# A change to a kernel

A Trainium2 kernel in raw Bass. Each change is traced through the code before it is run; then its result is given, and at the end why.

## The inputs

From the reference program:

~~~python
D_MODEL = 1024
BATCH = 1
SEQ = 128
DEPTH = 2
DEC_BATCH = 1
DEC_SEQ = 512
PAST_LEN = 128
GRID_W = 64
EPS = 1e-6
F_MIN = 1e-20
CHUNK = 64
H_A = 8
DK_A = 128
DV_A = D_MODEL // H_A
F_A = H_A * DK_A
DVT_A = H_A * DV_A
HGRN_IN = F_A + DVT_A + F_A + F_A + DVT_A
H_B = 4
DK_B = D_MODEL // 2 // H_B
DV_B = D_MODEL // H_B
KT_B = H_B * DK_B
DVT_B = H_B * DV_B
QKV_B = 2 * KT_B + DVT_B
GLA_RANK = 16
GATE_NORM = 16.0
CONV_K = 3
GLA_IN = QKV_B + DVT_B + 2 * GLA_RANK
P_HEADS = 8
N_KEYS = 128
N_EXPERTS = N_KEYS * N_KEYS
P_TOPK = 16
P_QDIM = 256
P_HALF = P_QDIM // 2
PEER_CHUNK = 128
N_A = (DEPTH + 1) // 2
N_B = DEPTH // 2
kernel_name = "hybrid_hgrn2_gla_peer_diffusion_step"
f32 = jnp.float32
_drawn_inputs = setup_inputs
def setup_inputs(seed: int = 0) -> dict:
    key = jax.random.key(seed)
    ks = jax.random.split(key, 26)
    nrm = lambda k, shape, s: jax.random.normal(k, shape, jnp.float32) * s
    return {
        "x_prompt": nrm(ks[0], (BATCH, SEQ, D_MODEL), 1.0),
        "x_sample": nrm(ks[1], (DEC_BATCH, DEC_SEQ, D_MODEL), 1.0),
        "state_hgrn": nrm(ks[2], (DEC_BATCH, N_A, 2, H_A, DK_A, DV_A), 0.5),
        "state_gla": nrm(ks[3], (DEC_BATCH, N_B, 2, H_B, DK_B, DV_B), 1.0),
        "c": nrm(ks[4], (DEC_BATCH, D_MODEL), 1.0),
        "c_ctx": nrm(ks[5], (D_MODEL,), 1.0),
        "ada_w": nrm(ks[6], (DEPTH, D_MODEL, 6 * D_MODEL), 0.5 * D_MODEL ** -0.5),
        "ada_b": nrm(ks[7], (DEPTH, 6 * D_MODEL), 0.02),
        "norm1_w": 1.0 + nrm(ks[8], (DEPTH, D_MODEL), 0.02),
        "norm2_w": 1.0 + nrm(ks[9], (DEPTH, D_MODEL), 0.02),
        "final_norm_w": 1.0 + nrm(ks[10], (D_MODEL,), 0.02),
        "hgrn_w_in": nrm(ks[11], (N_A, D_MODEL, HGRN_IN), D_MODEL ** -0.5),
        "hgrn_lb": nrm(ks[12], (N_A, 2, F_A), 0.5),
        "hgrn_gnorm_w": 1.0 + nrm(ks[13], (N_A, DV_A), 0.02),
        "hgrn_w_out": nrm(ks[14], (N_A, DVT_A, D_MODEL), DVT_A ** -0.5),
        "gla_w_in": nrm(ks[15], (N_B, D_MODEL, GLA_IN), D_MODEL ** -0.5),
        "gla_conv_w": nrm(ks[16], (N_B, CONV_K, CONV_K, QKV_B), 1.0 / CONV_K),
        "gla_w_gate": nrm(ks[17], (N_B, 2, GLA_RANK, KT_B), GLA_RANK ** -0.5),
        "gla_b_gate": nrm(ks[18], (N_B, 2, KT_B), 0.1),
        "gla_gnorm_w": 1.0 + nrm(ks[19], (N_B, DV_B), 0.02),
        "gla_w_out": nrm(ks[20], (N_B, DVT_B, D_MODEL), DVT_B ** -0.5),
        "peer_w_q": nrm(ks[21], (DEPTH, D_MODEL, P_HEADS * P_QDIM), D_MODEL ** -0.5),
        "peer_keys": nrm(ks[22], (DEPTH, P_HEADS, 2, N_KEYS, P_HALF), P_HALF ** -0.5),
        "peer_u": nrm(ks[23], (DEPTH, N_EXPERTS, D_MODEL), D_MODEL ** -0.5),
        "peer_v": nrm(ks[24], (DEPTH, N_EXPERTS, D_MODEL), 0.5),
    }
def setup_inputs(seed=0):
    import zlib
    import numpy as np
    out = dict(_drawn_inputs(seed))
    spreads = {}
    factors = {'state_hgrn': 8.0,
     'state_gla': 5.08,
     'norm2_w': 3.202,
     'final_norm_w': 2.923,
     'hgrn_gnorm_w': 5.205,
     'gla_gnorm_w': 8.0}
    for name, (base, spread) in spreads.items():
        noise = np.random.default_rng([zlib.crc32(name.encode()), seed]).standard_normal(out[name].shape)
        drawn = base * np.exp(spread * noise) if base else spread * noise
        out[name] = __import__('jax').numpy.asarray(drawn.astype(out[name].dtype))
    for name, factor in factors.items():
        out[name] = (out[name] * factor).astype(out[name].dtype)
    return out
~~~

## The kernel

This version passes the check below. Parts that the changes do not touch are left out, as marked.

~~~python
import numpy as np
from contextlib import ExitStack
import concourse.bass as bass
from concourse import mybir
F32 = mybir.dt.float32
F32R = mybir.dt.float32r
BF16 = mybir.dt.bfloat16
U32 = mybir.dt.uint32
U16 = mybir.dt.uint16
I32 = mybir.dt.int32
ALU = mybir.AluOpType
ACT = mybir.ActivationFunctionType
AX = mybir.AxisListType
P = 128
D = 1024
DC = D // P
TS, TC = 512, 128
T = TS + TC
NT = T // P
# ... lines 20 to 22 left out
EPS = 1e-6
# ... lines 24 to 35 left out
RING = 8
VEC = {}
# ... lines 38 to 47 left out
def alone(eng, passed):
    eng.sem_inc(passed, 1)
def halves():
    return [(0, slice(0, HALF)), (1, slice(HALF, T))]
def parts():
    return [(0, slice(0, TS)), (1, slice(TS, T))]
class Mixer:
    def __init__(self, kind):
        self.gla = kind == "gla"
        self.heads = 4 if self.gla else 8
        self.dv = D // self.heads
# ... lines 59 to 127 left out
def setup(nc, a, c, x_sp, x_saved):
# ... lines 129 to 132 left out
    with ExitStack() as s:
# ... lines 134 to 151 left out
        sq = [sb(f"sq{i}", [P, T]) for i in range(2)]
# ... lines 153 to 157 left out
        ada_mm, row_out, row_turned, mod_done, iot, sig, rows_z, squared, gathered = (sem(n) for n in
# ... lines 159 to 180 left out
        def _(pool):
# ... lines 182 to 199 left out
            for k in range(1, DC):
                pool.wait_ge(squared, k + 1)
# ... lines 202 to 222 left out
        def _(dve):
# ... lines 224 to 263 left out
            NCB = NB // P
            def add_bias(n):
                l, at = n // NBL, n % NBL * NCB
                bias = c["vec"][:, VEC["ada_b"] + 48 * l + at:VEC["ada_b"] + 48 * l + at + NCB]
                dve.wait_ge(row_turned, n + 1)
                nc.vector.tensor_tensor(c["mod"][:, l, at:at + NCB, :], pc[n % 2][:, :, :],
                                        bias.unsqueeze(2).to_broadcast([P, NCB, 2]), ALU.add).then_inc(mod_done, 1)
# ... lines 271 to 283 left out
        def _(act):
# ... lines 285 to 297 left out
            def square(k):
                if k >= 3:
                    act.wait_ge(gathered, k - 2)
                act.activation(sq[k % 2][:, :] if k else c["acc"][:, :], xT[:, k, :], ACT.Square).then_inc(squared, 1)
# ... lines 302 to 319 left out
                    last = nc.tensor.transpose(pt[g % 2][:, 0, :], rows[:, g, :], c["ident"][:, :])
# ... lines 321 to 352 left out
class Norm:
# ... lines 354 to 356 left out
        self.spread = [spread_s[:, t, :] for t in range(NT - 1)] + [spread_c]
        self.by = [spread_s.rearrange("p t n -> p (t n)"), spread_c]
        self.w0 = VEC["norm2" if which else "norm1"] + 8 * layer
        self.sh, self.sc = 24 * which, 24 * which + 8
        self.inv = c["inv"][:, 0:NT]
        self.summed, self.inverted, self.rooted, self.spread_done, self.y_done, self.hi_done, self.lo_done = (
            sem(n) for n in ("n_summed", "n_inverted", "n_rooted", "n_spread_done", "n_y_done", "n_hi_done",
                             "n_lo_done"))
    def tensor(self, pe):
# ... lines 366 to 369 left out
        last.then_inc(self.summed, 1)
        pe.wait_ge(self.rooted, 1)
        for t in range(NT):
            last = nc.tensor.matmul(self.spread[t], self.inv[:, t:t + 1].to_broadcast([P, P]), c["ident"][:, :],
                                    start=True, stop=True)
        last.then_inc(self.spread_done, 1)
    def root(self, act):
        act.wait_ge(self.inverted, 1)
        act.activation(self.inv, self.inv, ACT.Sqrt).then_inc(self.rooted, 1)
    def high(self, act, k):
        act.wait_ge(self.y_done, k + 1)
        for v, cols in parts():
            last = act.activation(self.h_hi[:, k, cols], self.y[k % 3][:, cols], ACT.Identity,
                                  bias=self.c["mod"][:, self.layer, self.sh + k, v:v + 1])
        last.then_inc(self.hi_done, 1)
    def vector(self, dve):
        nc, c = self.nc, self.c
        dve.wait_ge(self.summed, 1)
# ... lines 388 to 390 left out
        dve.drain().then_inc(self.inverted, 1)
# ... lines 392 to 418 left out
        for i, cols in halves():
# ... lines 420 to 430 left out
def mixer(nc, a, c, mx, h_hi, h_lo, weights, out, layer, x_saved):
    oT = c["x"]
    NV, DV, NCH, TURNS, H = mx.nv, mx.dv, mx.nch, mx.turns, mx.heads
    w_in = a["gla_w_in" if mx.gla else "hgrn_w_in"][0].rearrange("(k p) n -> p k n", p=P)
    s0 = a["state_gla" if mx.gla else "state_hgrn"][0, 0]
    s_new = out[3 if mx.gla else 2][0, 0]
    w_out = a["gla_w_out" if mx.gla else "hgrn_w_out"][0].rearrange("(k p) n -> p k n", p=P)
    gw = VEC["gla_g" if mx.gla else "hgrn_g"]
    w_raw, w_hi, w_lo = weights
    L, E = len(mx.late), len(mx.early)
    KEY_TURNS = [(g, [(g + n, d, t) for n, (d, t) in enumerate(tiles)]) for g, tiles in (
        (0, [(0, 0), (0, 1), (0, 2), (0, 3)]), (4, [(0, 4), (1, 0), (1, 1), (1, 2)]), (8, [(1, 3), (1, 4)]))]
    VALUES = NT * NV
    VALUE_TURNS = [list(range(n, min(n + 4, VALUES))) for n in range(0, VALUES, 4)]
    NG = len(KEY_TURNS) + len(VALUE_TURNS)
    KVR = 4 // NV
    WITH_STATE = [(0, 0), (0, 1), (0, 2), (0, 4), (1, 3), (1, 2), (1, 1), (1, 4)]
    tag = "gla" if mx.gla else "hgrn"
    UNIT_G = 1.0 / 16.0 if mx.gla else 1.0
    STEPS = [1, 2, 4, 8, 16, 32, 64]
    FINE_AT = [5 * P + n * NF * FINE for n in range(2)] + [8 * P + n * NF * FINE for n in range(3)]
    with ExitStack() as s:
        sb = lambda n, sh, dt=F32: s.enter_context(nc.sbuf_tensor(f"{n}_{tag}", sh, dt))
        sem = stage_semaphores(nc, s, f"_{tag}")
        ps = lambda n, sh: s.enter_context(nc.psum_tensor(f"{n}_{tag}", sh, F32))
        zc = sb("zc", [P, 2, T])
        k2 = sb("k2", [P, 2, T]) if mx.gla else None
# ... lines 458 to 461 left out
        v = sb("v", [P, NV, T])
        og = sb("og", [P, NV, T])
# ... lines 464 to 467 left out
        S = sb("S", [P, 2, NT, DV])
        pp = [ps(f"pp{i}", [P, 512]) for i in range(2)]
        pS = ps("pS", [P, 12 * P])
        pT = ps("pT", [P, 4, P])
        pX = ps("pX", [P, 4, P])
        pO = ps("pO", [P, 4, P])
# ... lines 474 to 484 stand in the diff
        kept = [sem(f"kept{d}") for d in range(2)]
        w_loaded = [sem(f"w_loaded{i}") for i in range(2)]
        if mx.gla:
            wg = sb("wg", [P, 2, P])
            lowT = sb("lowT", [P, T])
            wg_in, wg_zero, conv_done, v_ready, sig_done, kd_done, ln_done, logs_done = (sem(n) for n in (
                "wg_in", "wg_zero", "conv_done", "v_ready", "sig_done", "kd_done", "ln_done", "logs_done"))
        block = s.enter_context(nc.Block())
# ... lines 493 to 499 stand in the diff
        per_buf = [len([j for j in range(NCH) if j % 2 == b]) for b in range(2)]
        early_buf = [len([j for j in range(L, NCH) if j % 2 == b]) for b in range(2)]
        ODD = NCH % 2
# ... lines 503 to 505 left out
        def column(h, j):
            _, col0, step = mx.chunks[j]
            return h * step + (col0 + (step if j >= L else 0))
# ... lines 509 to 514 left out
        def w_out_made(b):
            return (H - 1) * NCH + (PRE + E + L + b + 1)
        def w_out_loaded(b):
            return loaded_value(H - 1, L - 2 + b) + 16
        def turn_of(j):
            return j
        def halves_done(h, turn, i):
            return h * (2 * TURNS) + (2 * (PRE + TURNS - L + turn) + i + 1)
        def before(h, j):
            if j >= 2 and not (isinstance(h, int) and h == -1 and j - 2 < L):
                return 0, j - 2
            if isinstance(h, int) and h == -1:
# ... lines 527 to 564 left out
        def out_slot(t):
            if t < 3:
                return (pO, pX, pT)[t][:, 0:NV, :]
            first = (0, 8 * P)[t - 3]
            return pS[:, first:first + NV * P].rearrange("p (v t) -> p v t", t=P)
        def tap_ap(h, y, x, tap0):
            n = 3 * y + x
            first = (VEC["conv"] + 16 * n if n < 8 else VEC["conv8"]) + tap0[0]
            return c["vec"][:, bass.ds(h * tap0[1] + first, 1)]
        @block.sync
        def _(sp):
# ... lines 576 to 585 left out
            def head(h, final):
                sp.wait_ge(o_done, h * NT + 1)
                alone(sp, sp_passed)
                sp.wait_ge(s_out, h * 32 + 32)
                sp.dma_start(S[:, 0, 0, :], s0[0][bass.ds(h, 1)].rearrange("o p v -> p (o v)")).then_inc(s_in, 16)
                sp.dma_start(S[:, 1, 3, :], s0[1][bass.ds(h, 1)].rearrange("o p v -> p (o v)")).then_inc(s_in, 16)
# ... lines 592 to 598 left out
                if final:
                    for b in range(2):
                        sp.wait_ge(*lo_done(h, L - 2 + b))
# ... lines 602 to 606 left out
                for d in range(2):
                    sp.dma_start(s_new[d][bass.ds(h, 1)].rearrange("o p v -> p (o v)"), S[:, d, 4, :]) \
                        .then_inc(s_out, 16)
            sp.sem_inc(s_out, 32)
# ... lines 611 to 621 left out
            sp.wait_ge(s_out, 32 * H + 32)
        @block.gpsimd
        def _(pool):
            def lo(h, j):
                pool.wait_ge(w_hi_done, chunks_done(h, j))
                b = j % 2
                pool.tensor_tensor(w_lo[b][:, :, :], w_raw[b][:, :, :], w_hi[b][:, :, :].bitcast(F32),
                                   ALU.subtract).then_inc(lo_done(h, j)[0], 1)
            def head(h, final):
                for n in range(NV):
                    pool.wait_ge(gate_in, h * NV + (n + 1))
                    pool.tensor_tensor(og[:, n, :], og[:, n, :], sig_og, ALU.mult).then_inc(gate_done, 1)
# ... lines 634 to 658 left out
        def _(act):
# ... lines 660 to 672 left out
            def copy(dst, turn, h, func=ACT.Copy, bias=None, which=BOTH):
                for i in which:
                    cols = halves()[i][1]
# ... lines 676 to 679 left out
                    act.activation(dst[:, cols], pp[i][:, 0:HALF], func, **kw).then_inc(copied, 1)
            def value_chunk(h, n, which=BOTH):
                for i in which:
                    cols = halves()[i][1]
# ... lines 684 to 686 left out
                    act.activation(zc[:, n, cols], pp[i][:, 0:HALF], ACT.Copy).then_inc(copied, 1)
# ... lines 688 to 701 left out
            def decays(h):
# ... lines 703 to 713 left out
                act.activation(zc[:, 1, :], zc[:, 0, :], ACT.Sigmoid).then_inc(q_sig_done, 1)
                act.drain()
                alone(act, act_passed)
                for d in range(2):
                    oml, lb = (c[n][:, bass.ds(h + 8 * d, 1)] for n in ("oml", "lb"))
                    act.activation(f2[:, d, :], g2[:, d, :], ACT.Identity, scale=oml, bias=lb)
                act.drain().then_inc(f_ready, 1)
                for d in range(2):
                    act.activation(run[:, 1 + 2 * d, :], run[:, 1 + 2 * d, :], ACT.Identity,
                                   scale=c["oml"][:, bass.ds(h + 8 * d, 1)])
                act.drain().then_inc(qk_ready, 1)
            def decay_exp(h):
                act.wait_ge(logs_done, h + 1)
                act.activation(f2[:, :, :], g2[:, :, :], ACT.Exp, scale=UNIT_G).then_inc(f_ready, 1)
# ... lines 728 to 732 left out
            def turned_copies(h, g0, groups):
                for i, (first, n) in enumerate(groups):
                    g = g0 + i
                    act.wait_ge(turned, h * NG + (g + 1))
                    act.activation(tt[:, first:first + n, :], turned_bank(g)[:, 0:n, :], ACT.Copy).then_inc(turned_out, 1)
            def turned_keys(h):
                turned_copies(h, 0, [(first, len(tiles)) for first, tiles in KEY_TURNS])
            def turned_values(h):
                turned_copies(h, len(KEY_TURNS), [(10 + tiles[0], len(tiles)) for tiles in VALUE_TURNS])
            def output_gates(h, n, final, which=BOTH):
                if 0 in which:
                    if n:
                        act.wait_ge(gate_done, h * NV + n)
                    elif not (isinstance(h, int) and h == 0):
                        act.wait_ge(gated, h)
                for i in which:
                    cols = halves()[i][1]
                    act.wait_ge(proj, halves_done(h, NV + n, i))
                    act.activation(sig_og[:, cols], pp[i][:, 0:HALF], ACT.Sigmoid)
                    last = act.activation(og[:, n, cols], pp[i][:, 0:HALF], ACT.Copy)
                    last.then_inc(copied, 1)
                if 1 in which:
                    act.drain().then_inc(gate_in, 1)
                    next_hi(h, NV + n, final)
            def squares(h):
                act.drain()
                for n in range(NV):
# ... lines 760 to 768 stand in the diff
                if mx.gla:
                    convolved = [k2[:, 0, :], k2[:, 1, :], v[:, 0, :], v[:, 1, :]]
                    def sig(j):
# ... lines 772 to 779 left out
                    act.activation(kd, run[:, 1, :], ACT.Copy, scale=2.0).then_inc(kd_done, 1)
# ... lines 781 to 783 left out
                    value_chunk(h, 1, (0,))
                    keep(h, 2, 4)
                    value_chunk(h, 1, (1,))
                    next_hi(h, 1, final)
# ... lines 788 to 798 stand in the diff
                    if not final:
                        early(h, 0)
                    turned_values(h)
                    if not final:
# ... lines 803 to 806 left out
                else:
# ... lines 808 to 815 left out
                        early(h, 0, (0,))
                    if not first_of(h):
                        roots(h - 1)
                    keep(h, 5, 7)
# ... lines 820 to 827 stand in the diff
                        early(h, 2)
                        decays(h + 1)
                for t in range(NT):
                    act.wait_ge(o_done, h * NT + (1 + t + 1))
                    act.activation(oT[:, bass.ds(h * NV, NV), t * P:(t + 1) * P], out_slot(t), ACT.Copy) \
                        .then_inc(o_out, 1)
                    if t == 2 and mx.gla and not final:
                        decay_exp(h + 1)
                squares(h)
                if final:
                    for b in range(2):
                        act.wait_ge(w_loaded[b], w_out_loaded(b))
                        act.wait_ge(proj, halves_done(h, L - 2 + b, 1))
                        act.activation(w_hi[b][:, :, :], w_raw[b][:, :, :], ACT.Copy).then_inc(w_hi_done, 1)
                    roots(h)
            act.sem_inc(o_out, 1)
            nm.root(act)
            if mx.gla:
                act.wait_ge(w_loaded[0], 16)
                act.activation(w_hi[0][:, :, :], w_raw[0][:, :, :], ACT.Copy).then_inc(w_hi_done, 1)
            else:
                hi(-1, L)
            for k in range(DC):
                nm.high(act, k)
                if k == 2 and not mx.gla:
                    hi(-1, L + 1)
            act.wait_ge(x_saved, 16 * layer + 16)
            if mx.gla:
                for i, cols in halves():
                    act.wait_ge(proj, i + 1)
                    act.activation(lowT[:, cols], pp[i][:, 0:HALF], ACT.Copy).then_inc(copied, 1)
                hi(-1, L)
                hi(-1, L + 1)
# ... lines 861 to 863 left out
            if mx.gla:
# ... lines 865 to 870 left out
        def _(dve):
# ... lines 872 to 876 left out
            def conv(h, j0, half):
# ... lines 878 to 883 left out
                for y, x in taps[4 * half:4 * half + 4]:
                    r0, r1 = max(0, 1 - y), min(ROWS, ROWS + 1 - y)
                    w0, w1 = max(0, 1 - x), min(GRID_W, GRID_W + 1 - x)
                    for j in pair:
# ... lines 888 to 890 left out
                        if y == 1:
                            u0, u1 = TS + max(0, 1 - x), TS + min(TC, TC + 1 - x)
                            nc.vector.scalar_tensor_tensor(dst[:, u0:u1], zsl[:, u0 + x - 1:u1 + x - 1],
                                                           tap_ap(h, y, x, where[j]), dst[:, u0:u1], ALU.mult, ALU.add)
                        nc.vector.scalar_tensor_tensor(
                            gd[:, r0:r1, w0:w1], gz[:, r0 + y - 1:r1 + y - 1, w0 + x - 1:w1 + x - 1],
                            tap_ap(h, y, x, where[j]), gd[:, r0:r1, w0:w1], ALU.mult, ALU.add)
# ... lines 898 to 905 left out
            def lo(h, j, final):
                if j < L or not final:
                    b = j % 2
                    dve.wait_ge(w_hi_done, chunks_done(h, j))
                    nc.vector.tensor_sub(w_lo[b][:, :, :], w_raw[b][:, :, :], w_hi[b][:, :, :].bitcast(F32)) \
                        .then_inc(lo_dve, 1)
            def head(h, final):
                def silu(j):
                    dve.wait_ge(sig_done, h * 4 + (j + 1))
                    return nc.vector.scalar_tensor_tensor(dests[j], convolved[j], scales[j], g2[:, j % 2, :],
                                                          ALU.mult, ALU.mult)
# ... lines 917 to 919 left out
                def gate(h):
                    dve.wait_ge(squared, h * NV + NV)
                    dve.wait_ge(gate_done, h * NV + NV)
                    alone(dve, dve_passed)
                    for n in range(NV):
                        o = oT[:, bass.ds(h * NV + n, 1), :].rearrange("p o t -> p (o t)")
                        last = nc.vector.scalar_tensor_tensor(o, o, c["vec"][:, gw + n:gw + n + 1], og[:, n, :],
# ... lines 927 to 939 stand in the diff
                        pairs = tots[s][:, :, :].rearrange("p d (n h) -> p d n h", h=2)
                        nc.vector.tensor_mul(tots[s + 1][:, :, :], pairs[:, :, :, 0], pairs[:, :, :, 1])
                        for d in range(2):
                            dve.wait_ge(kept[d], h * len(STEPS) + (s + 1))
# ... lines 944 to 946 left out
                dve.wait_ge(o_done, h * NT + 1)
                if mx.gla:
# ... lines 949 to 952 left out
                    decayed_queries()
                    double(0, 2)
                    lo(h, 2, final)
                    if not first:
# ... lines 957 to 969 stand in the diff
                    dve.drain().then_inc(v_ready, 1)
                else:
                    dve.wait_ge(q_sig_done, h + 1)
                    nc.vector.tensor_mul(q, zc[:, 0, :], zc[:, 1, :])
# ... lines 974 to 979 left out
                    double(0, 1)
                    lo(h, 2, final)
                    if not first:
# ... lines 983 to 992 stand in the diff
                    fine = pS[:, FINE_AT[t0]:FINE_AT[t1 - 1] + NF * FINE].rearrange("p (t l j) -> p t l j", l=NF, j=FINE)
                    nc.vector.tensor_mul(fm[:, t0:t1], fine, c["fine_mask"][:, :, :].unsqueeze(1)
                                         .to_broadcast([P, t1 - t0, NF, FINE]))
                dve.drain()
                nc.vector.tensor_reduce(near[:, :, :], fm.rearrange("p t l j -> p t j l"), AX.X, ALU.add)
                dve.drain()
                nc.vector.tensor_copy(am[:, :, :].rearrange("p t (b j) -> p t b j", j=FINE),
                                      near[:, :, :].unsqueeze(2).to_broadcast([P, NT, P // FINE, FINE]))
                dve.drain()
                nc.vector.copy_predicated(am[:, :, :].rearrange("p t j -> p (t j)"),
                                          c["coarse_mask"][:, :, :].rearrange("p t j -> p (t j)").bitcast(U16),
                                          pS[:, 0:NT * P]).then_inc(masked, 1)
                dve.wait_ge(s_in, h * 32 + 32)
                for i, (d, t) in enumerate(WITH_STATE):
                    dve.wait_ge(kv, h * 8 + (i // KVR + 1) * KVR)
                    r = (i % KVR) * NV
                    update = (pX, pO)[i // KVR % 2][:, r:r + NV, :].rearrange("p a b -> p (a b)")
                    if t == NT - 1:
                        nc.vector.tensor_copy(S[:, d, t, :], update)
                    else:
                        nxt = t + 1 if d == 0 else t - 1
                        nc.vector.scalar_tensor_tensor(S[:, d, nxt, :], S[:, d, t, :], ebl[:, d, t:t + 1],
                                                       update, ALU.mult, ALU.add)
# ... lines 1016 to 1021 stand in the diff
                    dve.wait_ge(w_hi_done, chunks_done(h + 1, 0))
                    nc.vector.tensor_sub(w_lo[0][:, :, :], w_raw[0][:, :, :], w_hi[0][:, :, :].bitcast(F32)) \
                        .then_inc(lo_first, 1)
                if mx.gla and not final:
                    dve.wait_ge(copied, halves_done(h, L + 1, 1))
# ... lines 1027 to 1030 left out
            if mx.gla:
                dve.wait_ge(copied, halves_done(-1, L + 1, 1))
# ... lines 1033 to 1040 left out
        def _(pe):
            pe.sem_inc(o_done, 1)
            def free(h, turn, i):
                if not (isinstance(h, int) and h == -1 and PRE == 0 and turn == L):
                    pe.wait_ge(copied, halves_done(h, turn - 1, i))
            def project(h, j):
                pe.wait_ge(*lo_done(h, j))
                for i, cols in halves():
                    free(h, j, i)
                    split_product(nc, pp[i][:, 0:HALF], w_hi[j % 2], w_lo[j % 2], h_hi, h_lo, cols).then_inc(proj, 1)
            def project_early(h, j0):
                for j in range(j0, NCH):
                    project(h, j)
                if mx.gla:
                    pe.wait_ge(wg_in, h * 32 + 64)
                    for d in range(2):
                        for i, cols in halves():
                            free(h, NCH + d, i)
                            nc.tensor.matmul(pp[i][:, 0:HALF], wg[96:128, d, :], lowT[96:128, cols],
# ... lines 1060 to 1081 stand in the diff
                    for r, src in enumerate(tiles):
                        last = nc.tensor.transpose(turned_bank(g)[:, r, :], src, c["ident"][:, :])
                    last.then_inc(turned, 1)
                def turn_values():
                    if mx.gla:
                        pe.wait_ge(v_ready, h + 1)
                    for i, tiles in enumerate(VALUE_TURNS):
                        turn(len(KEY_TURNS) + i, [v[:, n % NV, n // NV * P:(n // NV + 1) * P] for n in tiles])
                def level_scores(t, l):
                    if l < 3:
                        blocks = ([(64 * b, 64 - 64 * b, 64) for b in range(2)], [(64 * b, 64 * b, 64) for b in range(2)],
                                  [(32 * b, 32 * b, 32) for b in range(4)])[l]
                        for r, col, n in blocks:
                            nc.tensor.matmul(pS[r:r + n, t * P + col:t * P + col + n], ex[:, 1, l, t * P + r:t * P + r + n],
# ... lines 1096 to 1098 left out
                def near_scores(t, slot, keys, queries):
                    at = FINE_AT[t] + slot * FINE
                    for r in range(0, P, FINE):
                        tok = slice(t * P + r, t * P + r + FINE)
                        last = nc.tensor.matmul(pS[r:r + FINE, at:at + FINE], keys[:, tok], queries[:, tok],
                                                start=True, stop=True)
                    return last
                pe.wait_ge(o_out, h * NT + 1)
                for d in range(2):
                    pe.wait_ge(run_at[d], h * (len(STEPS) + 1) + (len(STEPS) + 1))
                for g, (first, tiles) in enumerate(KEY_TURNS):
                    turn(g, [run[:, 1 + 2 * d, t * P:(t + 1) * P] for _, d, t in tiles])
                if not mx.gla:
# ... lines 1112 to 1124 stand in the diff
                for t in range(NT):
                    last = near_scores(t, NF - 1, kd, q)
                last.then_inc(att, 1)
                if mx.gla:
                    turn_values()
                pe.wait_ge(turned_out, h * NG + NG)
                for i, (d, t) in enumerate(WITH_STATE):
                    if i >= 2 * KVR and i % KVR == 0:
                        pe.wait_ge(s_done, h * 8 + (i - KVR))
                    r = (i % KVR) * NV
                    nc.tensor.matmul((pX, pO)[i // KVR % 2][:, r:r + NV, :], tt[:, d * NT + t, :],
                                     tt[:, 10 + t * NV:10 + t * NV + NV, :], start=True, stop=True).then_inc(kv, 1)
                if not final:
                    project_early(h, L + 1 if mx.gla else L + 2)
                pe.wait_ge(masked, h + 2)
                pe.wait_ge(s_done, h * 8 + 8)
                for t in range(NT):
                    tok = slice(t * P, (t + 1) * P)
                    for vv in range(NV):
                        terms = [(tt[:, 10 + t * NV + vv, :], am[:, t, :])]
                        if t < NT - 1:
                            terms += [(S[:, d, t, vv * P:(vv + 1) * P], run[:, 2 * d, tok]) for d in range(2)]
                        for n, (lhsT, rhs) in enumerate(terms):
                            last = nc.tensor.matmul(out_slot(t)[:, vv, :], lhsT, rhs, start=(n == 0),
                                                    stop=(n == len(terms) - 1))
                    last.then_inc(o_done, 1)
# ... lines 1151 to 1156 stand in the diff
            if mx.gla:
                project(-1, L)
            project_early(-1, L + 1)
            head(0, False)
# ... lines 1161 to 1163 left out
def mix_out(nc, a, c, mx, h_hi, h_lo, weights, x_sp, layer):
    AHEAD = 2
    w_out = a["gla_w_out" if mx.gla else "hgrn_w_out"][0].rearrange("(k p) n -> p k n", p=P)
    w_raw, w_hi, w_lo = weights
    oT = c["x"]
    with ExitStack() as s:
        sb = lambda n, sh, dt=F32: s.enter_context(nc.sbuf_tensor(f"{n}_mo{layer}", sh, dt))
        sem = stage_semaphores(nc, s, f"_mo{layer}")
        ps = lambda n, sh: s.enter_context(nc.psum_tensor(f"{n}_mo{layer}", sh, F32))
        x = sb("x", [P, DC, T])
        sq = sb("sq", [P, DC, T])
        pp = [[ps(f"pp{j}_{i}", [P, 512]) for i in range(2)] for j in range(AHEAD)]
        hi_done, lo_done, w_hi_done, w_lo_done, proj, added, x_ready, squared, x_in = (sem(n) for n in (
            "hi_done", "lo_done", "w_hi_done", "w_lo_done", "proj", "added", "x_ready", "squared", "x_in"))
# ... lines 1178 to 1195 left out
        def _(act):
# ... lines 1197 to 1200 left out
            def square(k):
                act.wait_ge(x_ready, k + 1)
                act.activation(sq[:, k, :] if k else c["acc"][:, :], c["x"][:, k, :], ACT.Square).then_inc(squared, 1)
# ... lines 1204 to 1234 left out
        def _(dve):
# ... lines 1236 to 1239 left out
            def gather(k):
                dve.wait_ge(squared, k + 1)
# ... lines 1242 to 1258 left out
def retrieve(nc, a, c, h_hi, h_lo, chosen, layer):
# ... lines 1260 to 1263 left out
    with ExitStack() as s:
        sb = lambda n, sh, dt=F32: s.enter_context(nc.sbuf_tensor(f"{n}_re{layer}", sh, dt))
        sem = stage_semaphores(nc, s, f"_re{layer}")
        ps = lambda n, sh: s.enter_context(nc.psum_tensor(f"{n}_re{layer}", sh, F32))
# ... lines 1268 to 1282 left out
        pS = [ps(f"pS{i}", [P, 8, P]) for i in range(2)]
# ... lines 1284 to 1288 left out
        dve_passed = sem("dve_passed")
# ... lines 1290 to 1304 left out
        nm = Norm(nc, c, h_hi, h_lo, layer, 1, sem, y, pS[0][:, 0, 0:NT], pS[1][:, 0:4, :], pS[1][:, 4, :])
# ... lines 1306 to 1343 left out
        def _(act):
# ... lines 1345 to 1350 left out
            def copies(h, b):
# ... lines 1352 to 1354 left out
                for i, cols in halves():
                    act.wait_ge(proj, h * 4 + (4 + 2 * b + i + 1))
                    act.activation(qT[b][:, cols], pq[i][:, 0:HALF], ACT.Copy).then_inc(q_out, 1)
# ... lines 1358 to 1396 left out
        def _(pe):
# ... lines 1398 to 1400 left out
            def project(h, b, turns=True):
                pe.wait_ge(k_loaded[b], h * 16 + 16)
                pe.wait_ge(k_out, h * 2 + (1 + b))
                nc.tensor.transpose(pk[:, :], kraw[b][:, :], c["ident"][:, :]).then_inc(k_turned, 1)
                pe.wait_ge(w_lo_done, h * 2 + (2 + b + 1))
                for i, cols in halves():
                    if i == 1 and turns:
                        turn_row(h - 1, b)
                    pe.wait_ge(q_out, h * 4 + (1 + 2 * b + i))
                    split_product(nc, pq[i][:, 0:HALF], w_hi[b], w_lo[b], h_hi, h_lo, cols).then_inc(proj, 1)
# ... lines 1411 to 1420 left out
            nc.tensor.transpose(pk[:, :], kraw[0][:, :], c["ident"][:, :]).then_inc(k_turned, 1)
# ... lines 1422 to 1454 left out
        def _(dve):
# ... lines 1456 to 1470 left out
            with dve.Fori(0, PH) as h:
# ... lines 1472 to 1476 left out
                for rows, n, at in ((slice(0, 4), 16, 0), (slice(4, 8), 4, 64), (slice(8, 16), 1, 80)):
                    r = rows.stop - rows.start
                    first = top[:, 0, :, rows].unsqueeze(3).to_broadcast([P, NT, r, n])
# ... lines 1480 to 1490 left out
            if later:
                dve.wait_ge(mod_done, 2 * PH)
                bias = c["vec"][:, VEC["ada_b"] + 48 * (layer + 1):VEC["ada_b"] + 48 * (layer + 2)]
# ... lines 1494 to 1496 left out
def route(nc, c, chosen, gates_dram, ctx_index, ctx_gate, layer):
    UNIT = 8
    RING = 4
# ... lines 1500 to 1504 left out
    with ExitStack() as s:
        sb = lambda n, sh, dt=F32: s.enter_context(nc.sbuf_tensor(f"{n}_ro{layer}", sh, dt))
        sem = stage_semaphores(nc, s, f"_ro{layer}")
        ps = lambda n, sh: s.enter_context(nc.psum_tensor(f"{n}_ro{layer}", sh, F32))
# ... lines 1509 to 1526 left out
        first = [sb(f"first{i}", [P, UNIT, P]) for i in range(RING)]
# ... lines 1528 to 1532 left out
        iot, iota_up, sub_done, exp_done, ranked, gated, tr, tr_out, spread, taken, collected, found_out, keyed = (
            sem(n) for n in ("iot", "iota_up", "sub_done", "exp_done", "ranked", "gated", "tr", "tr_out", "spread",
# ... lines 1535 to 1546 left out
        def _(pool):
# ... lines 1548 to 1550 left out
            with pool.Fori(0, PER // RING) as i:
                for b in range(RING):
                    pool.wait_ge(first_hot, i * RING + (b + 1))
                    gate = gateT[:, bass.ds(i * (RING * UNIT) + b * UNIT, UNIT)]
                    pool.tensor_tensor(first[b][:, :, :], first[b][:, :, :],
                                       gate.unsqueeze(2).to_broadcast([P, UNIT, P]), ALU.mult).then_inc(weighed, 1)
        @block.vector
        def _(dve):
# ... lines 1559 to 1584 left out
            dve.drain().then_inc(gated, 1)
            def look_up(g):
                t0, t1 = groups[g]
                for n in range(LOOK):
# ... lines 1589 to 1591 left out
                    dve.wait_ge(spread, g * LOOK + n + 1)
                    if n >= 4:
                        dve.wait_ge(collected, g * LOOK + n - 3)
                    nc.vector.scalar_tensor_tensor(picked[n % 4][:, 0:t1 - t0], rankT[:, l, t0:t1], float(r),
                                                   bb[n % 2][:, 0:t1 - t0], ALU.is_equal, ALU.mult).then_inc(taken, 1)
# ... lines 1597 to 1600 left out
            with dve.Fori(0, PER // RING) as i:
                for b in range(RING):
                    dve.wait_ge(mm, i * RING + (b + 1))
                    hots(first[b], 0, i, b).then_inc(first_hot, 1)
# ... lines 1605 to 1620 left out
        def _(pe):
            pe.sem_inc(mm, RING)
            def turn(dst, src):
                return nc.tensor.transpose(dst, src, c["ident"][:, :])
# ... lines 1625 to 1642 left out
            pe.wait_ge(gated, 1)
# ... lines 1644 to 1647 left out
            def look_up(g):
                t0, t1 = groups[g]
                w = slice(0, t1 - t0)
                def spread_key(n):
                    if n >= 2:
                        pe.wait_ge(taken, g * LOOK + n - 1)
                    nc.tensor.matmul(bb[n % 2][:, w], sel[:, n % TOPK, :], keyT[:, n // TOPK, t0:t1],
                                     start=True, stop=True).then_inc(spread, 1)
# ... lines 1656 to 1688 left out
        def _(act):
# ... lines 1690 to 1726 left out
            for n in range(TD // STORE):
# ... lines 1728 to 1730 left out
                with act.Fori(0, PER_STORE // RING) as i:
# ... lines 1732 to 1734 left out
                    for b in range(RING):
# ... lines 1736 to 1738 left out
                        if b == 0:
                            distances(i, n, 1)
                            act.drain()
                            act.activation(second[OWN][:, :, :], second[OWN][:, :, :], ACT.Relu, scale=-1.0,
                                           bias=c["one"][:, 0:1]).then_inc(second_act, 1)
# ... lines 1744 to 1753 left out
def experts(nc, a, c, h_hi, h_lo, x_sp, gates_dram, ctx_index, ctx_gate, layer, x_saved):
# ... lines 1755 to 1761 left out
    with ExitStack() as s:
        sb = lambda n, sh, dt=F32: s.enter_context(nc.sbuf_tensor(f"{n}_ex{layer}", sh, dt))
        sem = stage_semaphores(nc, s, f"_ex{layer}")
        ps = lambda n, sh: s.enter_context(nc.psum_tensor(f"{n}_ex{layer}", sh, F32))
# ... lines 1766 to 1784 left out
        py = [ps(f"py{i}", [P, HALF_D]) for i in range(NB)]
# ... lines 1786 to 1789 left out
        squared, gathered, x_added, h_turned, h_read, row_free, rows_dotted, rows_gelu, rows_done, y_act, y_dve, y_turned = (
            sem(n) for n in ("squared", "gathered", "x_added", "h_turned", "h_read", "row_free", "rows_dotted",
# ... lines 1792 to 1823 left out
        def _(pool):
# ... lines 1825 to 1835 left out
            for k in range(1, DC):
                pool.wait_ge(squared, k + 1)
                if k >= 2:
                    pool.wait_ge(gathered, k - 1)
                pool.tensor_tensor(c["acc"][:, :], c["acc"][:, :], rows[k % 2][:, 0:T], ALU.add).then_inc(gathered, 1)
        @block.scalar
        def _(act):
# ... lines 1843 to 1874 left out
            for k in range(DC):
# ... lines 1876 to 1878 left out
                act.activation(rows[k % 2][:, 0:T] if k else c["acc"][:, :], xT[:, k, :], ACT.Square).then_inc(squared, 1)
        @block.vector
        def _(dve):
# ... lines 1882 to 1892 left out
            def gathered(i, j, of_v):
# ... lines 1894 to 1897 left out
                if of_v:
                    nc.vector.scalar_tensor_tensor(row_acc[g][:, :], rows[j][:, :], factor[:, j:j + 1],
                                                   row_acc[g][:, :], ALU.mult, ALU.add).then_inc(row_free, 1)
                else:
                    nc.vector.tensor_tensor_reduce(rows[j][:, :], rows[j][:, :], h_row[g][:, :], 1.0, 0.0,
                                                   ALU.mult, ALU.add, accum_out=dots[:, j:j + 1]).then_inc(row_free, 1)
# ... lines 1904 to 2012 left out
                last_ = nc.tensor.transpose(pT[:, k, :], u_raw[0][:, k * P:(k + 1) * P], c["ident"][:, :])
# ... lines 2014 to 2033 left out
                    last_ = nc.tensor.transpose(dst, src[:, k * P:(k + 1) * P], c["ident"][:, :])
                last_.then_inc(y_turned, 1)
def finish(nc, c, out):
    with ExitStack() as s:
        sb = lambda n, sh, dt=F32: s.enter_context(nc.sbuf_tensor(f"{n}_fi", sh, dt))
        sem = stage_semaphores(nc, s, f"_fi")
        ps = lambda n, sh: s.enter_context(nc.psum_tensor(f"{n}_fi", sh, F32))
        x, inv = c["x"], c["inv"][:, 0:NT]
# ... lines 2042 to 2044 left out
        weighed, summed, inverted, rooted, tr, out_a, out_d, stored = (sem(n) for n in
# ... lines 2046 to 2056 left out
        def _(pe):
# ... lines 2058 to 2060 left out
            last.then_inc(summed, 1)
# ... lines 2062 to 2070 left out
        def _(act):
            act.wait_ge(inverted, 1)
            act.activation(inv, inv, ACT.Sqrt)
            act.drain().then_inc(rooted, 1)
            for t in range(NT):
                act.wait_ge(tr, 2 * t + 1)
                act.activation(y[:, t, 0:512], pt[2 * t % 4][:, :, :].rearrange("p a b -> p (a b)"), ACT.Copy,
                               scale=inv[:, t:t + 1]).then_inc(out_a, 1)
        @block.vector
        def _(dve):
            def weigh(k):
                w = VEC["final"] + k
                nc.vector.tensor_scalar(x[:, k, :], x[:, k, :], c["vec"][:, w:w + 1], None, ALU.mult).then_inc(weighed, 1)
            weigh(0)
            weigh(1)
            dve.wait_ge(summed, 1)
# ... lines 2087 to 2089 left out
            dve.drain().then_inc(inverted, 1)
            for k in range(2, DC):
                weigh(k)
            dve.wait_ge(rooted, 1)
            for t in range(NT):
                dve.wait_ge(tr, 2 * t + 2)
                nc.vector.tensor_scalar(y[:, t, 512:1024], pt[(2 * t + 1) % 4][:, :, :].rearrange("p a b -> p (a b)"),
                                        inv[:, t:t + 1], None, ALU.mult).then_inc(out_d, 1)
# ... lines 2098 to 2114 left out
~~~

## The check

Each version is built for the chip and then run in the instruction-level simulator with its race detector on. The run must end, and the outputs must be finite and agree with the reference within bounds. A version can fail by a data race, a semaphore race, a deadlock, NaN or inf, wrong values, a read of memory that it has not written, or a refusal by the build. The simulator fills memory that was never written with NaN and refuses most reads of bytes that still belong to an earlier tile. The race detector takes semaphore waits and drains, with what follows from them, as order. Queue order serves between TensorE's matmuls and transposes, except in the row-tile case below; on another engine it does not order a compute instruction's write after an earlier compute instruction's read, whatever the distance. It also counts as data races, when nothing orders them, two engines on one PSUM bank and 32-partition quadrant, reads included; two matmuls from different row tiles of one tiling mode into one bank and quadrant; and two Pool instructions in which different Q7 cores both read or both write the same 16 partitions, the cores being counted from each operand's start partition. A wait on an engine's compute instruction covers its earlier compute instructions. Most reads of SBUF or PSUM bytes last written under another tensor's name are refused, padding included.

## Change 1, to the kernel above

~~~diff
--- before.py
+++ after.py
@@ -474,11 +474,11 @@
         q, kd, f2, ebl = own[:, 0, :], own[:, 1, :], tots[0], tots[len(STEPS)]
         fm = own[:, :, :].rearrange("p a t -> p (a t)")[:, 0:NT * NF * FINE].rearrange("p (t l j) -> p t l j", l=NF, j=FINE)
         (w_hi_done, lo_first, lo_dve, proj, copied, f_ready, qk_ready, turned, turned_out, kv, s_done, att, masked,
-         o_done, o_out, s_in, s_out, gate_in, gate_done, gated, squared, summed, rooted, normed, q_sig_done, sp_passed,
+         o_done, o_out, s_in, s_out, gate_in, gate_done, gated, squared, summed, inverted, rooted, o_spread, normed, q_sig_done, sp_passed,
          act_passed) = (
             sem(n) for n in ("w_hi_done", "lo_first", "lo_dve", "proj", "copied", "f_ready", "qk_ready", "turned",
                              "turned_out", "kv", "s_done", "att", "masked", "o_done", "o_out", "s_in", "s_out",
-                             "gate_in", "gate_done", "gated", "squared", "summed", "rooted", "normed", "q_sig_done", "sp_passed",
+                             "gate_in", "gate_done", "gated", "squared", "summed", "inverted", "rooted", "o_spread", "normed", "q_sig_done", "sp_passed",
                              "act_passed"))
         dve_passed = sem("dve_passed")
         run_at = [sem(f"run_at{d}") for d in range(2)]
@@ -493,7 +493,9 @@
         sig_og = am[:, :, :].rearrange("p t j -> p (t j)")
         scratch = tt[:, :, :].rearrange("p n j -> p (n j)")
         sq = [scratch[:, n * T:(n + 1) * T] for n in range(NV)]
-        root = scratch[:, NV * T:(NV + 1) * T]
+        root = c["inv"][:, 0:NT]
+        spread_at = [pO[:, t, :] for t in range(NT - 1)] + [pS[:, 8 * P:9 * P]]
+        spread_by = [pO[:, :, :].rearrange("p t j -> p (t j)"), pS[:, 8 * P:9 * P]]
         nm = Norm(nc, c, h_hi, h_lo, layer, 0, sem, [ex[:, 0, i, :] for i in range(3)], pO[:, 1, 0:NT], pX[:, :, :],
                   pO[:, 0, :])
         PRE = 1 if mx.gla else 0
@@ -760,9 +762,8 @@
                     act.activation(sq[n], oT[:, bass.ds(h * NV + n, 1), :].rearrange("p o t -> p (o t)"), ACT.Square) \
                         .then_inc(squared, 1)
             def roots(h):
-                act.wait_ge(summed, h + 1)
-                act.activation(root, pS[:, 0:T], ACT.Sqrt, scale=float(D / mx.dv), bias=c["eps"][:, 0:1]) \
-                    .then_inc(rooted, 1)
+                act.wait_ge(inverted, h + 1)
+                act.activation(root, root, ACT.Sqrt).then_inc(rooted, 1)
             def first_of(h):
                 return isinstance(h, int) and h == 0
             def head(h, final):
@@ -788,11 +789,10 @@
                     keep(h, 4, 6)
                     output_gates(h, 0, final, (0,))
                     keep(h, 6, 7)
+                    if not first_of(h):
+                        roots(h - 1)
                     output_gates(h, 0, final, (1,))
                     output_gates(h, 1, final)
-                    if not first_of(h):
-                        roots(h - 1)
-                        act.wait_ge(normed, h)
                     turned_keys(h)
                     sig(2)
                     sig(3)
@@ -820,8 +820,6 @@
                     if not final:
                         early(h, 0, (1,))
                         early(h, 1)
-                    if not first_of(h):
-                        act.wait_ge(normed, h)
                     turned_keys(h)
                     turned_values(h)
                     if not final:
@@ -927,13 +925,18 @@
                                                               ALU.mult, ALU.mult)
                     last.then_inc(gated, 1)
                 def norm(h):
-                    dve.wait_ge(rooted, h + 1)
-                    nc.vector.reciprocal(root, root)
-                    dve.drain()
+                    dve.wait_ge(o_spread, h + 1)
+                    alone(dve, dve_passed)
                     for n in range(NV):
                         o = oT[:, bass.ds(h * NV + n, 1), :].rearrange("p o t -> p (o t)")
-                        last = nc.vector.tensor_mul(o, o, root)
+                        for (_, cols), by in zip(parts(), spread_by):
+                            last = nc.vector.tensor_mul(o[:, cols], o[:, cols], by)
                     last.then_inc(normed, 1)
+                def mean_squares(h):
+                    dve.wait_ge(summed, h + 1)
+                    nc.vector.tensor_scalar(root, pS[:, 0:NT], float(D / mx.dv), EPS, ALU.mult, ALU.add)
+                    dve.drain()
+                    nc.vector.reciprocal(root, root).then_inc(inverted, 1)
                 first = isinstance(h, int) and h == 0
                 def double(s0, s1):
                     for s in range(s0, s1):
@@ -957,13 +960,15 @@
                         gate(h - 1)
                     double(2, 4)
                     lo(h, 3, final)
+                    if not first:
+                        mean_squares(h - 1)
                     double(4, 7)
+                    if not first:
+                        norm(h - 1)
                     lo(h, 4, final)
                     dve.wait_ge(copied, halves_done(h, 1, 1))
                     conv(h, 2, 0)
                     lo(h, 5, final)
-                    if not first:
-                        norm(h - 1)
                     conv(h, 2, 1)
                     silu(2)
                     silu(3)
@@ -983,10 +988,12 @@
                         gate(h - 1)
                     double(1, 3)
                     lo(h, 3, final)
+                    if not first:
+                        mean_squares(h - 1)
                     double(3, 7)
-                    lo(h, 4, final)
                     if not first:
                         norm(h - 1)
+                    lo(h, 4, final)
                 dve.wait_ge(gate_done, h * NV + NV)
                 dve.wait_ge(att, h + 1)
                 for t0, t1 in ((0, 2), (2, NT)):
@@ -1016,6 +1023,7 @@
                     dve.drain().then_inc(s_done, 1)
                 if final:
                     gate(h)
+                    mean_squares(h)
                     norm(h)
                     dve.drain()
                 if ODD and not final:
@@ -1060,22 +1068,32 @@
                                              start=True, stop=True).then_inc(proj, 1)
             def sums(h):
                 pe.wait_ge(squared, h * NV + NV)
-                for c0, c1 in ((0, 512), (512, T)):
+                for t in range(NT):
                     for n in range(NV):
-                        last = nc.tensor.matmul(pS[:, c0:c1], c["ones_d"][:, :], sq[n][:, c0:c1], start=(n == 0),
-                                                stop=(n == NV - 1))
+                        last = nc.tensor.matmul(pS[:, t:t + 1], sq[n][:, t * P:(t + 1) * P], c["ones_d"][:, 0:1],
+                                                start=(n == 0), stop=(n == NV - 1))
                 last.then_inc(summed, 1)
+            def spread(h):
+                pe.wait_ge(rooted, h + 1)
+                for t in range(NT):
+                    last = nc.tensor.matmul(spread_at[t], root[:, t:t + 1].to_broadcast([P, P]), c["ident"][:, :],
+                                            start=True, stop=True)
+                last.then_inc(o_spread, 1)
             def head(h, final):
-                first = isinstance(h, int) and h == 0
+                at_start = isinstance(h, int) and h == 0
                 for j in range(L):
                     project(h, j)
-                    if j == 1 and not first:
+                    if j == 0 and not at_start:
                         pe.wait_ge(o_out, h * NT + 1)
                         sums(h - 1)
+                    if j == 2 and not at_start:
+                        spread(h - 1)
                 if not final:
                     project(h, L)
-                    if not mx.gla:
-                        project(h, L + 1)
+                if not mx.gla and not at_start:
+                    spread(h - 1)
+                if not final and not mx.gla:
+                    project(h, L + 1)
                 def turn(g, tiles):
                     if g >= 2:
                         pe.wait_ge(turned_out, h * NG + (g - 1))
@@ -1112,13 +1130,13 @@
                     turn_values()
                 for d in range(2):
                     pe.wait_ge(kept[d], h * len(STEPS) + len(STEPS))
-                if not first:
-                    pe.wait_ge(rooted, h)
                 if mx.gla:
                     pe.wait_ge(kd_done, h + 1)
                 for l in range(3):
                     for t in range(NT):
                         level_scores(t, l)
+                if not at_start:
+                    pe.wait_ge(normed, h)
                 for l in range(3, NL):
                     for t in range(NT):
                         level_scores(t, l)
@@ -1151,6 +1169,7 @@
                 if final:
                     pe.wait_ge(o_out, h * NT + NT + 1)
                     sums(h)
+                    spread(h)
             nm.tensor(pe)
             pe.wait_ge(lo_dve, 1)
             first_product(nc, pe, nm, pp, w_hi[L % 2 if PRE == 0 else 0], w_lo[L % 2 if PRE == 0 else 0], proj)
~~~

### Trace

1. Hunks in order.
- Semaphores: `inverted` and `o_spread` are added.
- Buffers: `root` moves from `tt` to `c["inv"][:, 0:NT]`. `spread_at`/`spread_by` name pO and pS columns 8P to 9P.
- ACT: `roots` becomes an in-place Sqrt after `inverted`. It moves before gate half 1 in GLA. Two `normed` waits go.
- DVE: new `mean_squares`; `norm` multiplies by PSUM; both are placed in the heads and the final.
- PE: `sums` gives one column per token tile; `spread` is new; `first` becomes `at_start`; the `rooted` wait goes and a `normed` wait comes in before `l >= 3`.

2. Values. `sums` has `sq[n]` slice [128 channels, 128 tokens] stationary and `ones_d[:, 0:1]` moving, so pS[:, t] holds token sums, one per partition. Tokens run t = 0..4, T = 640. `spread` gives out[i, j] = sum over p of root[p, t]·ident[p, j] = root[j, t], the form `Norm.tensor` uses. Mean times D/dv plus EPS, reciprocal, then Sqrt equals Sqrt followed by reciprocal. Spread tiles 0..3 cover columns 0..511 and tile 4 covers 512..639, which are `parts()`. The algebra agrees.

3. Accumulation in bank 0 of pS. Does the `start` for column t+1 clear a live group? For NV = 2 the order is t0n0, t0n1, t1n0, t1n1. Each group is complete before the next start clears bits, and data stay. No sum is lost.

4. Operands. `tensor_scalar` and each `tensor_mul` take one PSUM tensor input; the destination is SBUF fp32. `spread_at[t]` is 128 columns inside one bank; pO is 4·128·4 = 2048 bytes, and 8P·4 = 4096 bytes starts bank 2 of pS. All legal.

5. Chunk counts. `output_gates` uses turn NV+n. HGRN has NV = 1, with value turn 0 and gate turn 1, so L = 2 of 5 chunks; GLA has NV = 2 and turns 0..3, so L = 4 of 6. Does `if j == 2` fire twice in HGRN? The loop ends at j = 1, so HGRN spreads once through the separate branch, and GLA once at j = 2. `o_spread` rises once per head; `norm(h-1)` waits for h.

6. Who owned pO and pS before `spread(h-1)`? ACT read `out_slot(0)` = pO, slot 3 in pS bank 0 and slot 4 in bank 2. PE passes `pe.wait_ge(o_out, h * NT + 1)` before `sums`; at h = 1 that is 6 = 1 + 5 copies. DVE's kv reads of pO precede `s_done`, awaited before the output matmuls. Closed.

7. DVE reads pS[:, 0:NT] in `mean_squares`. Can PE overwrite bank 0 meanwhile? The next bank 0 writes are `level_scores` with l < 3, after `spread`, which waits `rooted`, incremented after `inverted`, incremented by the reciprocal. The removed `rooted` wait is thereby replaced.

8. DVE `norm` reads pO and pS bank 2 while PE continues. Levels 0..2 write at most column 4·128+127 = 639, banks 0 and 1. Fine scores start at 5P and 8P; the latter is bank 2, after `pe.wait_ge(normed, h)`. kv writes to pO also come after it. The keys' transposes run before that wait into `turned_bank(g)`, whose definition is left out. Its two-deep reuse fits two of the banks, but which ones cannot be read here.

9. `tt` and the removed ACT waits. They kept `turned_copies` from overwriting `root` in `tt`; `root` has left. Is `sq` in `tt` still being read by `sums`? ACT's `roots` precedes `turned_keys` and waits `inverted`, which follows `summed`. Head 0 never had a `normed` wait, so in-head hazards were closed otherwise. DVE work of the previous head precedes the reciprocal.

10. `root` ownership. PE reads it in `Norm.tensor`; DVE must see that spread to normalise before head 0. Later, `mean_squares` of the next head follows `dve.wait_ge(o_spread, h + 1)`, so the PE read is complete. Inside it, `dve.drain()` separates write and read; ACT waits for the reciprocal.

11. The old drain in `norm` also stood between `gate`'s write of `o` and its read. `alone` is only a `sem_inc`, no completion. However `o_spread` follows `rooted`, which follows `inverted` on a DVE instruction issued after `gate`. A wait covering that reciprocal covers the earlier gate writes. This holds in both heads and in the final sequence gate, mean_squares, norm.

12. GLA deadlock walk, h = 1. PE: project 0, sums, project 1, project 2, spread. Project 2 needs turn 1 copied, which `value_chunk(h, 1)` does. ACT: keep(2,4), next_hi, keep(4,6), gate half 0, keep(6,7), roots. Keep 6 needs DVE doublings up to s = 5, placed after `mean_squares`, which needs only `summed`. DVE's `double(4, 7)` needs kept 7, given before `roots`. `norm` then gets `o_spread`. Gate half 1 comes after `roots` but its projection half is already issued before spread. No cycle.

13. HGRN walk, h = 1. PE: 0, sums, 1, 2, spread, 3. ACT runs `early(h, 0, (0,))`, then `roots`; DVE reaches `mean_squares` after `double(1, 3)` and `lo(h, 3)`. Keeps 5..6 come after `roots`, and DVE needs them only in `double(3, 7)`, after `mean_squares`. `lo(h, 4)` now follows `norm`; PE needs chunk 4 only in `project_early`, after the score matmuls. Exactly where the first keeps stand is unprinted, yet `keep(h, 5, 7)` implies 0..4 came before, and step 4's doubling needs nothing from `roots`. Final head: L projections, spread, with no early copy required.

14. Earlier `sums` at j = 0: `o_out` and `squared` for the previous head come from ACT code ending that head, needing no projection 1. Final: ACT squares, PE sums, DVE means, ACT roots, PE spread, DVE norm; every link is forward.

15. Rename. The loop `for g, (first, tiles)` rebound `first`; `at_start` is not rebound, so `normed` is awaited for each head past 0, and at h = 0 it is skipped in both forms.

16. Weighing. No fault follows from printed lines. The riskiest new access is DVE's read of pO and pS bank 2 beside PE scores; `pe.wait_ge(normed, h)` before l = 3 closes it, with `turned_bank` the remaining unseen point. A pass is forecast, and if it fails, a bank conflict is the likeliest form.

Verdict before the run: it passes the check (chance of passing: 80 in 100).

### Result

The version passed the check. It also gave the right result on a Trainium2 chip.

## Why change 1 passed

A near version failed with a data race:

~~~text
PsumBankConflict: PSUM bank conflict (core 0): PE WRITE(pS_hgrn) and the earlier DVE READ(pS_hgrn) both use PSUM bank 4, partitions 0-31, and nothing orders them: the earlier instruction is DVE instruction #173 and engine PE is only synchronized with DVE instructions through #171.
Prior Instruction I-1694 : DVE TensorTensor out=[dt.float32@x_set:R[DVE_tmp_1699][[5120, 128], [1, 128]]] in=[dt.float32@x_set:R[DVE_tmp_1699][[5120, 128], [1, 128]], dt.float32@pS_hgrn_set+1024:[[1536, 128], [1, 128]]] op=AluOpType.mult  update:S[normed_hgrn]++1
[cut]
~~~

From that version to this one:

~~~diff
--- before.py
+++ after.py
@@ -1081,15 +1081,15 @@
                 last.then_inc(o_spread, 1)
             def head(h, final):
-                first = isinstance(h, int) and h == 0
+                at_start = isinstance(h, int) and h == 0
                 for j in range(L):
                     project(h, j)
-                    if j == 0 and not first:
+                    if j == 0 and not at_start:
                         pe.wait_ge(o_out, h * NT + 1)
                         sums(h - 1)
-                    if j == 2 and not first:
+                    if j == 2 and not at_start:
                         spread(h - 1)
                 if not final:
                     project(h, L)
-                if not mx.gla and not first:
+                if not mx.gla and not at_start:
                     spread(h - 1)
                 if not final and not mx.gla:
@@ -1136,5 +1136,5 @@
                     for t in range(NT):
                         level_scores(t, l)
-                if not first:
+                if not at_start:
                     pe.wait_ge(normed, h)
                 for l in range(3, NL):
~~~

The weak point is DVE's `norm`, which now reads its factors from PSUM (`spread_by`: pO, and pS columns 8P to 9P), while PE's fine scores for tiles 2 to 4 start at column 8P. What orders them is PE's `pe.wait_ge(normed, h)` before the levels from 3 up. It works because its guard is `at_start`.

In the near version the guard was `first`. Between its assignment and this use, the same function runs `for g, (first, tiles) in enumerate(KEY_TURNS)`, which leaves `first` at 8. `if not first` is then false for every head, so the wait is never emitted. The message matches: a DVE TensorTensor mult reads `pS_hgrn_set+1024` (8P) and updates `normed_hgrn`, and a PE write to the same bank finds PE synchronized only through DVE #171, before #173. The writing PE instruction is not printed; likely a fine score.

The original guarded `pe.wait_ge(rooted, h)` with the same overwritten name, so that wait was dead too. It was harmless: `norm` read only SBUF, and ACT's PSUM read in `roots` precedes `turned_keys`, whose `turned_out` PE awaits at g = 2.

The deciding rules are Python's rebinding, from the code, and the bank and quadrant conflict, in the message and the Trainium skill's PSUM page.

The trace in hindsight. Steps 8 and 15 decided it: step 8 rests the bank 2 read on the `normed` wait, and step 15 sees that `first` is rebound while `at_start` is not. Step 7 speaks of "the removed `rooted` wait" as replaced; that wait was never emitted, though its conclusion about `spread` stands. Recounted: 8P is column 1024, byte 4096, the third bank of pS; levels 0 to 2 end at column 639; `o_out` at h = 1 is 6. Step 8 left `turned_bank` open and step 13 the early keeps, both on left-out lines. The simulator pass shows no race or deadlock there; the definitions stay unseen. Step 9's "closed otherwise" is an inference from head 0.

To carry over. When a build-time guard decides whether a semaphore wait is emitted, check that no loop in the same function rebinds its name before the use, above all when a change makes another engine read PSUM that the wait must protect.
